# A change to a kernel

A Trainium2 kernel in Tile. Each change is traced through the code before it is run; then its result is given, and at the end why.

## The inputs

From the reference program:

~~~python
D_MODEL = 1024
BATCH = 1
SEQ = 2048
DEPTH = 1
CHUNK = 64
D_CONV = D_MODEL // 4
CONV_WIDTH = 31
REC_DK = 128
REC_DV = 128
D_REC = D_MODEL // 2
REC_HEADS = D_REC // REC_DV
ATT_HEAD_DIM = 64
D_ATT = D_MODEL // 4
ATT_HEADS = D_ATT // ATT_HEAD_DIM
ATT_LEFT_CHUNKS = 8
MAX_REL = 128
D_MIX = D_CONV + D_REC + D_ATT
D_IN = 2 * D_CONV + 4 * D_REC + 3 * D_ATT
D_FF = ((8 * D_MODEL // 3 + 255) // 256) * 256
ALPHA = (2 * DEPTH) ** 0.25
BETA = (8 * DEPTH) ** -0.25
LN_EPS = 1e-5
NEG_BIG = -1e30
TINY = 1e-30
kernel_name = 'hybrid_conformer_hgrn2_chunkattn_deepnorm'
_first_inputs = setup_inputs
_narrow_inputs = setup_inputs
~~~

The reference program's inputs, by name, type and shape:

~~~text
x: float32 [1, 2048, 1024]
c: float32 [1, 1024]
w_ada: float32 [1, 1024, 6144]
b_ada: float32 [1, 6144]
w_in: float32 [1, 1024, 3328]
conv_w: float32 [1, 31, 256]
conv_b: float32 [1, 256]
conv_ln_g: float32 [1, 256]
conv_ln_b: float32 [1, 256]
rec_lower_bound: float32 [1, 512]
rec_norm_g: float32 [1, 128]
rel_bias: float32 [1, 4, 257]
w_out: float32 [1, 1024, 1024]
ln1_g: float32 [1, 1024]
ln1_b: float32 [1, 1024]
ln2_g: float32 [1, 1024]
ln2_b: float32 [1, 1024]
w_ffn_in: float32 [1, 1024, 5632]
w_ffn_out: float32 [1, 2816, 1024]
~~~

## The kernel

This version passes the check below. Parts that the changes do not touch are left out, as marked.

~~~python
from contextlib import ExitStack, contextmanager
import concourse.bass as bass
import concourse.tile as tile
from concourse import mybir
from concourse.masks import make_identity
F32 = mybir.dt.float32
F32R = mybir.dt.float32r
U8 = mybir.dt.uint8
BF16 = mybir.dt.bfloat16
AF = mybir.ActivationFunctionType
ALU = mybir.AluOpType
PSUM = bass.MemoryType.PSUM
P = 128
D = 1024
KT = D // P
Q = 512
NB = Q // P
HALF = 1024
D_IN = 3328
D_FF = 2816
NF = D_FF // P
CONVW = 31
HIST = CONVW - 1
ALPHA = 2.0 ** 0.25
# ... lines 25 to 27 left out
BOOST = 2000
PASSES = ((0, 0), (0, 1), (1, 0))
N_PJ, N_FT, N_TMP, N_XB, N_WRAW, N_W, N_REC, N_G, N_BIAS = 4, 4, 8, 3, 3, 4, 3, 3, 1
# ... lines 31 to 33 left out
C_C = 0
C_BSH1, C_BSC1, C_BSH2, C_BSC2 = 8, 16, 24, 32
# ... lines 36 to 43 left out
R_G1, R_G2, R_LN1G, R_LN1B, R_LN2G, R_LN2B = range(6)
B_AV, B_AG, B_REC, B_RI, B_RG, B_Q, B_K, B_V = 0, 1, 2, 6, 8, 10, 11, 12
@contextmanager
def shifted(tc, delta):
    p = tc.cur_priority
    tc.cur_priority = p + delta
    yield
    tc.cur_priority = p
def hybrid_layer(tc, x, xT, cols, rows, bias, w_ada, w_in, w_out, w_fi, w_fo, out, dbg=None):
    nc = tc.nc
    T = x.shape[0]
    NQ = T // Q
    with ExitStack() as top:
        const = top.enter_context(tc.tile_pool(name="const", bufs=1))
        cs = const.tile([P, NCOL], F32, name="cs")
        nc.sync.dma_start(out=cs, in_=cols)
        ident = const.tile([P, P], F32, name="ident")
        make_identity(nc, ident)
        ones = const.tile([P, P], F32, name="ones")
        nc.gpsimd.memset(ones, 1.0)
        epsc = const.tile([P, 1], F32, name="epsc")
        nc.gpsimd.memset(epsc, EPS)
        cact = const.tile([P, KT], F32, name="cact")
        mod1 = const.tile([P, 16], F32, name="mod1")
        mod2 = const.tile([P, 16], F32, name="mod2")
        h2s = const.tile([P, KT], F32, name="h2s")
        h2b = const.tile([P, KT], F32, name="h2b")
# ... lines 71 to 84 stand in the diff
    x, xT, bias_d, w_ada, w_in, w_out, rows = (env[k] for k in ("x", "xT", "bias", "w_ada", "w_in", "w_out", "rows"))
    ident, ones, epsc, cact = (env[k] for k in ("ident", "ones", "epsc", "cact"))
# ... lines 87 to 97 stand in the diff
        return pa.tile([P, 512], F32, name="xb", tag="xb", bufs=N_XB)
    def chunks(a):
        return a.rearrange("p (c t) -> p c t", t=P)
    def psum(name):
        return pm.tile([P, Q], F32, name=name, tag="pm")
    e0 = pa.tile([P, KT], F32, name="e0")
    c0 = col(C_C, KT)
    nc.scalar.activation(out=e0, in_=c0, func=AF.Abs)
    nc.scalar.activation(out=e0, in_=e0, func=AF.Exp, scale=-1.0)
    nc.scalar.activation(out=e0, in_=e0, func=AF.Ln, bias=1.0)
    nc.vector.scalar_tensor_tensor(out=e0, in0=c0, scalar=0.0, in1=e0, op0=ALU.min, op1=ALU.subtract)
    nc.scalar.activation(out=e0, in_=e0, func=AF.Exp)
    nc.vector.tensor_tensor(out=cact, in0=c0, in1=e0, op=ALU.mult)
    def load_ada(alloc, acc, c0):
        for k2 in range(KT // 2):
            for k in range(2):
                kt = 2 * k2 + k
                st = alloc()
                nc.sync.dma_start(out=st, in_=w_ada[kt * P:(kt + 1) * P, c0:c0 + 512])
                if kt == 0:
                    nc.vector.tensor_scalar(out=acc, in0=st, scalar1=cact[:, 0:1], scalar2=None, op0=ALU.mult)
# ... lines 119 to 136 stand in the diff
        i = nst[0] % 14
        return pa.tile([P, 512], F32, name="ada_w", tag=f"y{'hl'[i % 2]}{1 + i // 2}")
# ... lines 139 to 146 stand in the diff
        pa.tile([P, 4], F32, name=n) for n in ("l0", "l1", "lb", "acol", "omlb", "ccol", "dcol", "ndcol"))
    nc.vector.tensor_tensor(out=l0, in0=lb4, in1=lb4, op=ALU.subtract)
    nc.scalar.activation(out=l0, in_=l0, func=AF.Exp)
    nc.vector.reciprocal(out=l1, in_=l0)
    nc.vector.tensor_tensor(out=l0, in0=l0, in1=l1, op=ALU.mult)
    nc.vector.tensor_tensor(out=lb, in0=l0, in1=l0, op=ALU.subtract)
    nc.vector.tensor_scalar(out=l1, in0=lb, scalar1=TINY, scalar2=2.0 ** 50, op0=ALU.max, op1=ALU.mult)
    nc.scalar.activation(out=acol, in_=l1, func=AF.Ln)
    nc.vector.tensor_scalar(out=acol, in0=acol, scalar1=-50.0 * LN2, scalar2=None, op0=ALU.add)
    nc.vector.tensor_scalar(out=omlb, in0=lb, scalar1=-1.0, scalar2=1.0, op0=ALU.mult, op1=ALU.add)
    nc.scalar.activation(out=ccol, in_=lb, func=AF.Ln, scale=-1.0, bias=1.0)
    nc.vector.tensor_tensor(out=dcol, in0=acol, in1=ccol, op=ALU.subtract)
    nc.vector.tensor_tensor(out=ndcol, in0=ccol, in1=acol, op=ALU.subtract)
# ... lines 160 to 166 stand in the diff
        nc.gpsimd.affine_select(out=pv, in_=pv, compare_op=ALU.is_ge, fill=0.0, base=0,
                                pattern=[[-2 * s, nb], [0, s]], channel_multiplier=1)
        nc.gpsimd.affine_select(out=pv, in_=pv, compare_op=ALU.is_ge, fill=0.0, base=s - 1,
# ... lines 170 to 181 stand in the diff
    state, uhist, kvprev = {}, {}, {}
    def split(src, hi, lo, eng=nc.vector):
        nc.scalar.copy(out=hi, in_=src)
        eng.tensor_tensor(out=lo, in0=src, in1=hi.bitcast(F32), op=ALU.subtract)
    def load_h(q):
# ... lines 187 to 194 stand in the diff
            hts[kt] = (hh, hl)
    def load_w(src, order):
        parts = {}
        for kp in order:
            raw = pa.tile([P, 2, 256], F32, name="wraw", tag="wraw", bufs=N_WRAW)
            nc.sync.dma_start(out=raw, in_=src[:, kp * 2:kp * 2 + 2, :])
            hi = pa.tile([P, 2, 256], F32R, name="whi", tag="whi", bufs=N_W)
            lo = pa.tile([P, 2, 256], F32R, name="wlo", tag="wlo", bufs=N_W)
            split(raw, hi, lo, nc.gpsimd if kp % 2 else nc.vector)
            parts[kp] = (hi, lo)
        return parts
    def proj_f(b):
        with shifted(tc, -BOOST):
            w = load_w(w_in[b], range(4))
        ps = [pj.tile([P, Q], F32, name="pjt", tag="pj") for _ in range(2)]
        for kt in range(KT):
            for j in range(2):
                for n, (a, c) in enumerate(PASSES):
                    nc.tensor.matmul(out=ps[j], lhsT=w[kt // 2][a][:, kt % 2, j * P:(j + 1) * P], rhs=hts[kt][c],
                                     start=(kt == 0 and n == 0), stop=(kt == KT - 1 and n == 2))
        return ps
    def proj_t(wsrc, lhs, order):
        with shifted(tc, -BOOST):
            w = load_w(wsrc, order)
        ps = [pj.tile([P, 2, 256], F32, name="pjt", tag="pj") for _ in range(2)]
        for ko, kp in enumerate(order):
            for k in range(2):
                for tt in range(NB):
                    for n, (a, c) in enumerate(PASSES):
                        nc.tensor.matmul(out=ps[tt // 2][:, tt % 2, :], lhsT=lhs[2 * kp + k][c][:, tt * P:(tt + 1) * P],
                                         rhs=w[kp][a][:, k, :],
                                         start=(ko == 0 and k == 0 and n == 0 and tt % 2 == 0),
                                         stop=(ko == 3 and k == 1 and n == 2 and tt % 2 == 1))
        return ps
    def new_y(i):
        yh = pa.tile([P, Q], F32R, name=f"yh{i}", tag=f"yh{i}")
        yl = pa.tile([P, Q], F32R, name=f"yl{i}", tag=f"yl{i}")
        ys[i] = (yh, yl)
        return yh, yl
    def softlog(z, a, bias=0.0):
        nc.scalar.activation(out=a, in_=z, func=AF.Abs, bias=bias)
        nc.scalar.activation(out=a, in_=a, func=AF.Exp, scale=-1.0)
    def log_sigmoid(z, a):
        softlog(z, a)
        nc.scalar.activation(out=a, in_=a, func=AF.Ln, bias=1.0)
    def conv_front(q):
        gp = proj_f(B_AG)
        sg, us = [], []
        for j in range(2):
            a = front()
            with shifted(tc, -BOOST):
                log_sigmoid(gp[j], a)
                nc.vector.scalar_tensor_tensor(out=a, in0=gp[j], scalar=0.0, in1=a, op0=ALU.min, op1=ALU.subtract)
                nc.scalar.activation(out=a, in_=a, func=AF.Exp)
# ... lines 249 to 262 stand in the diff
        return us
# ... lines 264 to 270 stand in the diff
                if t == 0:
                    nc.vector.tensor_scalar(out=ac, in0=us[j][:, 0:Q], scalar1=col(wc), scalar2=col(C_CONVB + j),
                                            op0=ALU.mult, op1=ALU.add)
                else:
                    nc.vector.scalar_tensor_tensor(out=ac, in0=us[j][:, t:t + Q], scalar=col(wc + t), in1=ac,
                                                   op0=ALU.mult, op1=ALU.add)
                yield accs
        yield accs
    def conv_back(accs):
        mean = psum("mean")
        for j in range(2):
            nc.tensor.matmul(out=mean, lhsT=ones, rhs=accs[j], start=j == 0, stop=j == 1)
        sq = []
        for j in range(2):
            nc.vector.scalar_tensor_tensor(out=accs[j], in0=mean, scalar=-1.0 / 256.0, in1=accs[j],
                                           op0=ALU.mult, op1=ALU.add)
            s = tmp()
            nc.scalar.activation(out=s, in_=accs[j], func=AF.Square)
            sq.append(s)
        var = psum("var")
        for j in range(2):
            nc.tensor.matmul(out=var, lhsT=ones, rhs=sq[j], start=j == 0, stop=j == 1)
        rs = tmp()
        nc.scalar.activation(out=rs, in_=var, func=AF.Ln, scale=1.0 / 256.0, bias=epsc[:, 0:1])
        nc.scalar.activation(out=rs, in_=rs, func=AF.Exp, scale=-0.5)
        for j in range(2):
            ac = accs[j]
            nc.vector.tensor_tensor(out=ac, in0=ac, in1=rs, op=ALU.mult)
            nc.vector.tensor_scalar(out=ac, in0=ac, scalar1=col(C_CLNG + j), scalar2=col(C_CLNB + j),
                                    op0=ALU.mult, op1=ALU.add)
            a = tmp()
            log_sigmoid(ac, a)
            nc.vector.scalar_tensor_tensor(out=a, in0=ac, scalar=0.0, in1=a, op0=ALU.min, op1=ALU.subtract)
            nc.scalar.activation(out=a, in_=a, func=AF.Exp)
            nc.vector.tensor_tensor(out=ac, in0=ac, in1=a, op=ALU.mult)
            split(ac, *new_y(j))
# ... lines 307 to 315 stand in the diff
            nc.vector.scalar_tensor_tensor(out=t, in0=z, scalar=0.0, in1=l, op0=ALU.min, op1=ALU.subtract)
            nc.vector.scalar_tensor_tensor(out=u, in0=z, scalar=0.0, in1=l, op0=ALU.max, op1=ALU.add)
            nc.scalar.copy(out=M[:, :, 64:192], in_=chunks(ps[1]))
        nc.scalar.activation(out=K.rearrange("p c t -> p (c t)"), in_=u, func=AF.Exp, scale=-1.0,
                             bias=ccol[:, h:h + 1])
        softlog(t, l, ndcol[:, h:h + 1])
        nc.scalar.activation(out=l, in_=l, func=AF.Ln, scale=omlb[:, h:h + 1], bias=omlb[:, h:h + 1])
        nc.vector.scalar_tensor_tensor(out=t, in0=t, scalar=dcol[:, h:h + 1], in1=l, op0=ALU.max, op1=ALU.add)
        nc.vector.tensor_tensor_scan(out=Bt.rearrange("p c t -> p (c t)"),
                                     data0=reset.rearrange("p c t -> p (c t)"), data1=t,
                                     initial=0.0, op0=ALU.mult, op1=ALU.add)
# ... lines 327 to 333 stand in the diff
        return V
    def rec_g(hp):
# ... lines 336 to 342 stand in the diff
        return gs
    def rec_head(q, h, kbm, V, G):
        K, B, M = kbm
        V = V[:, :, (h % 2) * P:(h % 2 + 1) * P]
        Kf, Bf = K.rearrange("p c t -> p (c t)"), B.rearrange("p c t -> p (c t)")
        qv = M[:, :, 64:192]
        at = atm[h % 2]
        eb = chunks(tmp())
        nc.scalar.activation(out=eb, in_=B, func=AF.Exp)
        kk = chunks(tmp())
# ... lines 353 to 361 stand in the diff
            nc.tensor.transpose(out=ktp[:, c, :], in_=kk[:, c, :], identity=ident)
        kt = chunks(tmp())
        nc.scalar.copy(out=kt, in_=ktp)
        up = chunks(psum("up"))
# ... lines 366 to 373 stand in the diff
                nc.vector.tensor_copy(out=dst, in_=up[:, 0, :])
                continue
            nc.vector.scalar_tensor_tensor(out=dst, in0=prev if c == 0 else S[:, c, :], scalar=el[:, c:c + 1],
                                           in1=up[:, c, :], op0=ALU.mult, op1=ALU.add)
        state[h] = last
        for s in (64, 32, 16, 8, 4, 2):
            nb = Q // (2 * s)
            Bv = Bf.rearrange("p (b w u) -> p b w u", w=2, u=s)
            Kv = Kf.rearrange("p (b w u) -> p b w u", w=2, u=s)
            dd = tmp().rearrange("p (b w u) -> p b w u", w=2, u=s)
            r = Bv[:, :, 0, s - 1:s]
            nc.gpsimd.tensor_tensor(out=dd, in0=Bv, in1=r.unsqueeze(2).broadcast_to([P, nb, 2, s]), op=ALU.subtract)
            nc.scalar.activation(out=dd[:, :, 0, :], in_=dd[:, :, 0, :], func=AF.Exp, scale=-1.0)
            nc.scalar.activation(out=dd[:, :, 1, :], in_=dd[:, :, 1, :], func=AF.Exp)
            nc.vector.tensor_tensor(out=dd[:, :, 0, :], in0=dd[:, :, 0, :], in1=Kv[:, :, 0, :], op=ALU.mult)
            ddf = dd.rearrange("p b w u -> p (b w u)")
            q4 = qv.rearrange("p c (b w u) -> p c b w u", w=2, u=s)[:, :, :, 1, :]
            d4 = ddf.rearrange("p (c b w u) -> p c b w u", c=NB, w=2, u=s)[:, :, :, 1, :]
            if s == 64:
                nc.vector.tensor_tensor(out=d4[:, :, 0, :], in0=d4[:, :, 0, :], in1=q4[:, :, 0, :], op=ALU.mult)
            else:
                nc.vector.tensor_tensor(out=d4, in0=d4, in1=q4, op=ALU.mult)
# ... lines 396 to 415 left out
        for i in range(2):
# ... lines 417 to 421 left out
            nc.vector.copy_predicated(out=av.rearrange("p c (b w) -> p c b w", w=2)[:, :, :, 1],
                                      mask=masks[1][:, 0:2, :], data=lp[:, :, 0:64])
# ... lines 424 to 445 left out
    def att_front(q):
        ps = proj_f(B_K)
# ... lines 448 to 458 left out
        ps = proj_f(B_Q)
# ... lines 460 to 466 left out
    def attention(q, kvq):
        kc, vc, qs = kvq
        kl, vl = kvprev.get("kv", (None, None))
        bias = {}
        ots = {}
        def scores(hd, i):
            j, hs = hd // 2, slice(64 * (hd % 2), 64 * (hd % 2) + 64)
            if i == 0:
                bt = pa.tile([P, 640], F32, name="bias_t", tag="bias_t", bufs=N_BIAS)
# ... lines 476 to 489 left out
            for bi, (w0, w1) in enumerate(bounds):
                sc = psum("sc")
# ... lines 492 to 509 left out
        def values(hd, i, p, nbk):
# ... lines 511 to 514 left out
            for g0, gn in ((0, min(nbk, 3)), (3, nbk - 3)):
                if gn <= 0:
                    continue
                tp = chunks(psum("tp"))
                for b in range(gn):
                    nc.tensor.transpose(out=tp[:, b, :], in_=p[:, (g0 + b) * P:(g0 + b + 1) * P], identity=ident)
                nc.scalar.copy(out=pT[:, g0:g0 + gn, :], in_=tp[:, 0:gn, :])
            for b in range(nbk):
                g = i + b - (nbk - 1)
                vt = vc if g >= 0 else vl
                nc.tensor.matmul(out=ots[j][hs, i * P:(i + 1) * P], lhsT=vt[:, g % NB, hd * 64:hd * 64 + 64],
                                 rhs=pT[:, b, :], start=b == 0, stop=b == nbk - 1)
            if hd % 2 == 1 and i == NB - 1:
                split(ots[j], *new_y(6 + j))
        units = [(hd, i) for hd in range(4) for i in range(NB)]
        pend = []
        for u in units:
            pend.append(u + scores(*u))
            if len(pend) > ATT_LAG:
                values(*pend.pop(0))
        for a in pend:
            values(*a)
        kvprev["kv"] = (kc, vc)
    def out_proj(q):
        for b in range(4):
            cl = slice(b * 256, (b + 1) * 256)
            g1t = pa.tile([P, 256], F32, name="g1t", tag="g1t", bufs=2)
            nc.sync.dma_start(out=g1t, in_=g1d[:, cl])
            zs = []
            for i in range(2):
                z = xhalf()
                r0 = q * Q + i * 256
                nc.sync.dma_start(out=z.rearrange("p (t c) -> p t c", t=2),
                                  in_=x[r0:r0 + 256, cl].rearrange("(t p) c -> p t c", p=P))
                zs.append(z)
            ps = proj_t(w_out[b], ys, (3, 2, 1, 0))
            for i in range(2):
                z = zs[i].rearrange("p (t c) -> p t c", t=2)
                y = xhalf().rearrange("p (t c) -> p t c", t=2)
                with shifted(tc, -BOOST):
                    nc.vector.tensor_tensor(out=y, in0=ps[i], in1=g1t.unsqueeze(1).broadcast_to([P, 2, 256]),
                                            op=ALU.mult)
                nc.vector.scalar_tensor_tensor(out=z, in0=z, scalar=ALPHA, in1=y, op0=ALU.mult, op1=ALU.add)
                for t in range(2):
                    nc.vector.bn_stats(out=zst[q][:, 2 * i + t, b, :], in_=z[:, t, :])
# ... lines 560 to 583 stand in the diff
        k0 = rec_front(0)
        v0 = rec_v(0)
        g0 = rec_g(0)
        return us, k0, v0, g0
    nxt = fronts_a(0)
    rest = ada_rest()
    for q in range(NQ):
        us, k0, V, G = nxt
        taps = conv_taps(us)
        accs = None
        kbm = k0
        for h in range(4):
            rec_head(q, h, kbm, V, G[h % 2])
            for _ in range(TAPS[h] if h < 3 else 0):
# ... lines 598 to 726 stand in the diff
            for t4 in range(4):
                tt = blk * 4 + t4
# ... lines 729 to 761 stand in the diff
    import numpy as np
    g = {k: np.ascontiguousarray(np.asarray(v)) for k, v in inp.items()}
    x = g["x"][0]
    def c(v):
        return v.reshape(-1, P).T
    ada = g["b_ada"][0].reshape(6, D)
    cw = g["conv_w"][0]
    cols = np.concatenate(
        [c(g["c"][0]), c(ada[0]), c(ada[1]), c(ada[3]), c(ada[4]), c(g["ln1_g"][0]), c(g["ln1_b"][0]),
         cw[:, 0:P].T, cw[:, P:2 * P].T, c(g["conv_b"][0]), c(g["conv_ln_g"][0]), c(g["conv_ln_b"][0]),
         c(g["rec_lower_bound"][0]), c(g["rec_norm_g"][0])], axis=1)
    rows = np.stack([ada[2], ada[5], g["ln1_g"][0], g["ln1_b"][0], g["ln2_g"][0], g["ln2_b"][0]])
    rel = np.arange(640)[None, :] - 512 - np.arange(P)[:, None]
    idx = np.clip(rel, -128, 128) + 128
    bias = g["rel_bias"][0][:, idx].transpose(1, 0, 2)
    wi = g["w_in"][0]
    rq, rf = wi[:, 512:1024].reshape(D, 4, 1, P), wi[:, 1024:1536].reshape(D, 4, 1, P)
    wi = np.concatenate([wi[:, 0:512], np.concatenate([rf, rq], axis=2).reshape(D, D), wi[:, 1536:]], axis=1)
    w_in = wi.reshape(KT, P, D_IN // 256, 256).transpose(2, 1, 0, 3)
    w_out = g["w_out"][0].reshape(KT, P, 4, 256).transpose(2, 1, 0, 3)
    w_fi = g["w_ffn_in"][0].reshape(KT, P, 2, NF, P).transpose(3, 1, 2, 0, 4)
    arr = {"x": x, "xT": x.T, "cols": cols, "rows": rows, "bias": bias, "w_ada": g["w_ada"][0], "w_in": w_in,
           "w_out": w_out, "w_fi": w_fi, "w_fo": g["w_ffn_out"][0]}
    return {k: np.ascontiguousarray(v) for k, v in arr.items()}
def kernel(**inputs):
# ... lines 787 to 791 left out
    for name, a in arr.items():
        arrays[f"in_{name}_dram"] = a
        args.append(nc.dram_tensor(f"in_{name}_dram", a.shape, mybir.dt.from_np(a.dtype), kind="ExternalInput").ap())
    T = arr["x"].shape[0]
    args.append(nc.dram_tensor("out_0_dram", (T, D), F32, kind="ExternalOutput").ap())
# ... lines 797 to 800 left out
~~~

## The check

Each version is built for the chip and then run in the instruction-level simulator with its race detector on. The run must end, and the outputs must be finite and agree with the reference within bounds. A version can fail by a data race, a semaphore race, a deadlock, NaN or inf, wrong values, a read of memory that it has not written, or a refusal by the build. The simulator fills memory that was never written with NaN and refuses most reads of bytes that still belong to an earlier tile. Tile gives a tile its slot at its first write; tiles of one tag take their slots in the order in which the code first writes them, while other ready work may be reordered; a deadlock over slots is found when the kernel is built.

## Change 1, to the kernel above

~~~diff
--- before.py
+++ after.py
@@ -71,14 +71,18 @@
         g1d = tc.dram_tile([P, D], F32, name="g1d")
         g2d = tc.dram_tile([P, D], F32, name="g2d")
         zst = [const.tile([P, NB, 4, 6], F32, name=f"zst{i}") for i in range(NQ)]
-        zd = [tc.dram_tile([P, NB, 256], F32, name=f"zd{i}") for i in range(NQ * 4)]
+        zall = tc.dram_tile([NQ * 4, P, NB, 256], F32, name="zall")
+        zd = [zall[i] for i in range(NQ * 4)]
         def col(i, n=1):
             return cs[:, i:i + n]
         nc.scalar.preload_act_table_set("natural_log_exp_and_others")
-        with ExitStack() as sa:
-            mixer_phase(tc, sa, locals())
-        with ExitStack() as sb:
-            ffn_phase(tc, sb, locals())
+        pj = top.enter_context(tc.tile_pool(name="pj", bufs=N_PJ, space=PSUM))
+        pm = top.enter_context(tc.tile_pool(name="pm", bufs=8 - N_PJ, space=PSUM))
+        env = locals()
+        with ExitStack() as sl:
+            mixer_phase(tc, sl, env)
+        ffn_phase(tc, env)
+        env["pf"].close()
 def mixer_phase(tc, es, env):
     nc = tc.nc
     NQ = env["NQ"]
@@ -87,11 +91,12 @@
     mod1, mod2, h2s, h2b, zst, zd, g1d, g2d = (
         env[k] for k in ("mod1", "mod2", "h2s", "h2b", "zst", "zd", "g1d", "g2d"))
     col = env["col"]
-    pa = es.enter_context(tc.tile_pool(name="pa", bufs=1))
-    pj = es.enter_context(tc.tile_pool(name="pj", bufs=N_PJ, space=PSUM))
-    pm = es.enter_context(tc.tile_pool(name="pm", bufs=8 - N_PJ, space=PSUM))
+    pj, pm = env["pj"], env["pm"]
+    pa = es.enter_context(tc.tile_pool(name="pa", bufs=1, side="left"))
+    rs_ = ExitStack()
+    pr = rs_.enter_context(tc.tile_pool(name="pr", bufs=1, side="right"))
     def front():
-        return pa.tile([P, Q], F32, name="ft", tag="ft", bufs=N_FT)
+        return pr.tile([P, Q], F32, name="ft", tag="ft", bufs=N_FT)
     def tmp(w=Q):
         return pa.tile([P, 640], F32, name="tmp", tag="tmp", bufs=N_TMP)[:, 0:w]
     def xhalf():
@@ -119,18 +124,18 @@
                 else:
                     nc.vector.scalar_tensor_tensor(out=acc, in0=st, scalar=cact[:, kt:kt + 1], in1=acc,
                                                    op0=ALU.mult, op1=ALU.add)
-    def ada_cols(c0, alloc, acc, ps, dst, one, bc):
-        load_ada(alloc, acc, c0)
+    def cols_out(acc, ps, dst, one, bc):
         for j in range(4):
             nc.tensor.matmul(out=ps[:, j:j + 1], lhsT=acc[:, j * P:(j + 1) * P], rhs=ones[:, 0:1],
                              start=True, stop=True)
         nc.vector.scalar_tensor_tensor(out=dst, in0=ps[:, 0:4], scalar=one, in1=col(bc, 4),
                                        op0=ALU.add, op1=ALU.add)
-    def ada_rows(c0, alloc, acc, ps, dst, row):
-        load_ada(alloc, acc, c0)
-        nc.sync.dma_start(out=dst, in_=row.partition_broadcast(P))
+    def rows_out(acc, g, row, dst):
+        nc.sync.dma_start(out=g, in_=row.partition_broadcast(P))
+        ps = pj.tile([P, Q], F32, name="rps", tag="pj")
         nc.tensor.matmul(out=ps, lhsT=ones, rhs=acc, start=True, stop=True)
-        nc.vector.scalar_tensor_tensor(out=dst, in0=ps, scalar=1.0, in1=dst, op0=ALU.add, op1=ALU.add)
+        nc.vector.scalar_tensor_tensor(out=g, in0=ps, scalar=1.0, in1=g, op0=ALU.add, op1=ALU.add)
+        nc.sync.dma_start(out=dst, in_=g)
     nst = [0]
     def early():
         nst[0] += 1
@@ -139,8 +144,10 @@
     for hf in range(2):
         for part in range(2):
             o = part * 8 + hf * 4
-            ada_cols(part * D + hf * 512, early, tmp(), pj.tile([P, Q], F32, name="mps", tag="pj"),
-                     mod1[:, o:o + 4], float(part), (C_BSC1 if part else C_BSH1) + hf * 4)
+            acc = tmp()
+            load_ada(early, acc, part * D + hf * 512)
+            cols_out(acc, pj.tile([P, Q], F32, name="mps", tag="pj"), mod1[:, o:o + 4], float(part),
+                     (C_BSC1 if part else C_BSH1) + hf * 4)
     sh1, sc1 = mod1[:, 0:8], mod1[:, 8:16]
     lb4 = col(C_LB, 4)
     l0, l1, lb, acol, omlb, ccol, dcol, ndcol = (
@@ -160,7 +167,7 @@
     masks = {}
     for s in (16, 8, 4, 2, 1):
         pat = tmp(64)
-        mk = pa.tile([P, NB, 64], U8, name=f"mask{s}")
+        mk = pr.tile([P, NB, 64], U8, name=f"mask{s}")
         nb = 64 // s
         pv = pat.rearrange("p (b u) -> p b u", u=s)
         nc.gpsimd.memset(pat, 1.0)
@@ -170,12 +177,12 @@
                                 pattern=[[2 * s, nb], [0, s]], channel_multiplier=-1)
         nc.gpsimd.tensor_copy(out=mk, in_=pat.unsqueeze(1).broadcast_to([P, NB, 64]))
         masks[s] = mk
-    dmask = pa.tile([P, 2, P], U8, name="dmask")
+    dmask = pr.tile([P, 2, P], U8, name="dmask")
     nc.gpsimd.tensor_copy(out=dmask, in_=ident.unsqueeze(1).broadcast_to([P, 2, P]))
-    reset = pa.tile([P, NB, P], BF16, name="reset")
+    reset = pr.tile([P, NB, P], BF16, name="reset")
     nc.gpsimd.memset(reset, 1.0)
     nc.gpsimd.memset(reset[:, :, 0:1], 0.0)
-    atm = [pa.tile([P, NB, P], F32, name=f"atm{i}") for i in range(2)]
+    atm = [pr.tile([P, NB, P], F32, name=f"atm{i}") for i in range(2)]
     for a in atm:
         nc.gpsimd.memset(a, 0.0)
     hts, ys = {}, {}
@@ -187,8 +194,8 @@
         for kt in range(KT):
             xt = front()
             nc.sync.dma_start(out=xt, in_=xT[kt * P:(kt + 1) * P, q * Q:(q + 1) * Q])
-            hh = pa.tile([P, Q], F32R, name=f"hh{kt}", tag=f"hh{kt}")
-            hl = pa.tile([P, Q], F32R, name=f"hl{kt}", tag=f"hl{kt}")
+            hh = pr.tile([P, Q], F32R, name=f"hh{kt}", tag=f"hh{kt}")
+            hl = pr.tile([P, Q], F32R, name=f"hl{kt}", tag=f"hl{kt}")
             nc.vector.tensor_scalar(out=xt, in0=xt, scalar1=sc1[:, kt:kt + 1], scalar2=sh1[:, kt:kt + 1],
                                     op0=ALU.mult, op1=ALU.add)
             split(xt, hh, hl)
@@ -249,14 +256,14 @@
             sg.append(a)
         vp = proj_f(B_AV)
         for j in range(2):
-            u = pa.tile([P, HIST + Q], F32, name=f"u{j}", tag=f"u{j}")
+            u = pr.tile([P, HIST + Q], F32, name=f"u{j}", tag=f"u{j}")
             if q == 0:
                 nc.vector.memset(u[:, 0:HIST], 0.0)
             else:
                 nc.vector.tensor_copy(out=u[:, 0:HIST], in_=uhist[j])
             with shifted(tc, -BOOST):
                 nc.vector.tensor_tensor(out=u[:, HIST:], in0=vp[j], in1=sg[j], op=ALU.mult)
-            uh = pa.tile([P, HIST], F32, name=f"uh{j}", tag=f"uh{j}", bufs=2)
+            uh = pr.tile([P, HIST], F32, name=f"uh{j}", tag=f"uh{j}", bufs=2)
             nc.vector.tensor_copy(out=uh, in_=u[:, Q:Q + HIST])
             uhist[j] = uh
             us.append(u)
@@ -264,7 +271,7 @@
     def conv_taps(us):
         accs = []
         for j in range(2):
-            ac = pa.tile([P, Q], F32, name="cacc", tag=f"cacc{j}")
+            ac = pr.tile([P, Q], F32, name="cacc", tag=f"cacc{j}")
             accs.append(ac)
             wc = C_CONVW + j * CONVW
             for t in range(CONVW):
@@ -307,9 +314,9 @@
     def rec_front(h):
         ps = proj_f(B_REC + h)
         z = ps[0]
-        K = pa.tile([P, NB, P], F32, name="recK", tag="recK", bufs=N_REC)
-        Bt = pa.tile([P, NB, P], F32, name="recB", tag="recB", bufs=N_REC)
-        M = pa.tile([P, NB, 192], F32, name="recM", tag="recM", bufs=N_REC)
+        K = pr.tile([P, NB, P], F32, name="recK", tag="recK", bufs=N_REC)
+        Bt = pr.tile([P, NB, P], F32, name="recB", tag="recB", bufs=N_REC)
+        M = pr.tile([P, NB, 192], F32, name="recM", tag="recM", bufs=N_REC)
         with shifted(tc, -BOOST):
             l, t, u = front(), front(), front()
             log_sigmoid(z, l)
@@ -327,7 +334,7 @@
         return K, Bt, M
     def rec_v(hp):
         vp = proj_t(w_in[B_RI + hp], hts, range(4))
-        V = pa.tile([P, NB, 256], F32, name="recV", tag="recV", bufs=2)
+        V = pr.tile([P, NB, 256], F32, name="recV", tag="recV", bufs=2)
         with shifted(tc, -BOOST):
             for i in range(2):
                 nc.scalar.copy(out=V[:, 2 * i:2 * i + 2, :], in_=vp[i])
@@ -336,7 +343,7 @@
         gp = proj_f(B_RG + hp)
         gs = []
         for j in range(2):
-            G = pa.tile([P, Q], F32, name="recG", tag="recG", bufs=N_G)
+            G = pr.tile([P, Q], F32, name="recG", tag="recG", bufs=N_G)
             with shifted(tc, -BOOST):
                 nc.scalar.copy(out=G, in_=gp[j])
             gs.append(G)
@@ -353,9 +360,9 @@
         nc.gpsimd.tensor_tensor(out=kk, in0=B[:, :, P - 1:P].broadcast_to([P, NB, P]), in1=B, op=ALU.subtract)
         nc.scalar.activation(out=kk, in_=kk, func=AF.Exp)
         nc.vector.tensor_tensor(out=kk, in0=kk, in1=K, op=ALU.mult)
-        el = pa.tile([P, NB], F32, name="recel", tag="recel", bufs=2)
+        el = pr.tile([P, NB], F32, name="recel", tag="recel", bufs=2)
         nc.vector.tensor_copy(out=el, in_=eb[:, :, P - 1])
-        qe = pa.tile([P, NB, P], F32, name="recqe", tag="recqe")
+        qe = pr.tile([P, NB, P], F32, name="recqe", tag="recqe")
         nc.vector.tensor_tensor(out=qe, in0=eb, in1=qv, op=ALU.mult)
         ktp = chunks(psum("ktp"))
         for c in range(NB):
@@ -366,8 +373,8 @@
         for c in range(NB):
             nc.tensor.matmul(out=up[:, c, :], lhsT=kt[:, c, :], rhs=V[:, c, :], start=True, stop=True)
         prev = state.get(h)
-        S = pa.tile([P, NB, P], F32, name="recS", tag="recS")
-        last = pa.tile([P, P], F32, name=f"recL{h}", tag=f"recL{h}", bufs=2)
+        S = pr.tile([P, NB, P], F32, name="recS", tag="recS")
+        last = pr.tile([P, P], F32, name=f"recL{h}", tag=f"recL{h}", bufs=2)
         for c in range(NB):
             dst = S[:, c + 1, :] if c < NB - 1 else last
             if c == 0 and prev is None:
@@ -560,24 +567,28 @@
                 nc.sync.dma_start(out=zd[q * 4 + b][:, 2 * i:2 * i + 2, :], in_=z)
     def ada_rest():
         for b in range(2):
-            g = tmp()
-            ada_rows(2 * D + b * 512, xhalf, tmp(), psum("rps"), g, rows[R_G1, b * 512:b * 512 + 512])
-            nc.sync.dma_start(out=g1d[:, b * 512:b * 512 + 512], in_=g)
-        yield
+            acc = xhalf()
+            load_ada(xhalf, acc, 2 * D + b * 512)
+            yield
+            g = xhalf()
+            rows_out(acc, g, rows[R_G1, b * 512:b * 512 + 512], g1d[:, b * 512:b * 512 + 512])
         for part in range(2):
             for hf in range(2):
+                acc = xhalf()
+                load_ada(xhalf, acc, (3 + part) * D + hf * 512)
+                yield
                 o = part * 8 + hf * 4
-                ada_cols((3 + part) * D + hf * 512, xhalf, tmp(), psum("mps"), mod2[:, o:o + 4], float(part),
+                cols_out(acc, pj.tile([P, Q], F32, name="mps", tag="pj"), mod2[:, o:o + 4], float(part),
                          (C_BSC2 if part else C_BSH2) + hf * 4)
-            yield
         nc.vector.tensor_tensor(out=h2s, in0=mod2[:, 8:16], in1=col(C_LN1G, KT), op=ALU.mult)
         nc.vector.tensor_tensor(out=h2b, in0=mod2[:, 8:16], in1=col(C_LN1B, KT), op=ALU.mult)
         nc.vector.tensor_tensor(out=h2b, in0=h2b, in1=mod2[:, 0:8], op=ALU.add)
         for b in range(2):
-            g = tmp()
-            ada_rows(5 * D + b * 512, xhalf, tmp(), psum("rps"), g, rows[R_G2, b * 512:b * 512 + 512])
-            nc.sync.dma_start(out=g2d[:, b * 512:b * 512 + 512], in_=g)
-        yield
+            acc = xhalf()
+            load_ada(xhalf, acc, 5 * D + b * 512)
+            yield
+            g = xhalf()
+            rows_out(acc, g, rows[R_G2, b * 512:b * 512 + 512], g2d[:, b * 512:b * 512 + 512])
     def fronts_a(q):
         load_h(q)
         us = conv_front(q)
@@ -598,129 +609,117 @@
                 accs = next(taps, accs)
             if h == 2:
                 conv_back(accs)
-            if q == 0:
-                next(rest, None)
             if h < 3:
                 kbm = rec_front(h + 1)
             if h == 1:
                 V = rec_v(1)
                 G = rec_g(1)
+            if h in (0, 2):
+                next(rest, None)
         kvq = att_front(q)
+        if q + 1 == NQ:
+            rs_.close()
         attention(q, kvq)
         if q + 1 < NQ:
             nxt = fronts_a(q + 1)
         out_proj(q)
-def layer_norm(tc, pool, z, epsc):
+        if q + 1 == NQ:
+            for _ in rest:
+                pass
+            pf = ExitStack()
+            env["pf"] = pf
+            env["p1"] = pf.enter_context(tc.tile_pool(name="p1", bufs=1, side="right"))
+            ffn_prologue(tc, env)
+def split_hl(nc, src, hi, lo):
+    nc.scalar.copy(out=hi, in_=src)
+    nc.vector.tensor_tensor(out=lo, in0=src, in1=hi.bitcast(F32), op=ALU.subtract)
+def h2_block(tc, env, pool, q, key):
     nc = tc.nc
-    st = pool.tile([P, 2, 6], F32, name="bnst", tag="bnst", bufs=2)
-    for i in range(2):
-        nc.vector.bn_stats(out=st[:, i, :], in_=z[:, i * 512:(i + 1) * 512])
-    mv = pool.tile([P, 2], F32, name="bnmv", tag="bnmv", bufs=2)
-    nc.vector.bn_aggr(out=mv, in_=st)
-    rs = pool.tile([P, 1], F32, name="bnrs", tag="bnrs", bufs=2)
-    nc.scalar.activation(out=rs, in_=mv[:, 1:2], func=AF.Ln, bias=epsc[:, 0:1])
-    nc.scalar.activation(out=rs, in_=rs, func=AF.Exp, scale=-0.5)
-    nc.vector.tensor_scalar(out=z, in0=z, scalar1=mv[:, 0:1], scalar2=rs[:, 0:1], op0=ALU.subtract, op1=ALU.mult)
-def ffn_phase(tc, es, env):
-    nc = tc.nc
-    T = env["T"]
-    rows, w_fi, w_fo, out = (env[k] for k in ("rows", "w_fi", "w_fo", "out"))
-    ident, epsc, h2s, h2b, zst, zd = (env[k] for k in ("ident", "epsc", "h2s", "h2b", "zst", "zd"))
-    NT = HALF // P
-    pb = es.enter_context(tc.tile_pool(name="pb", bufs=1))
-    pi = es.enter_context(tc.tile_pool(name="pi", bufs=4, space=PSUM))
-    po = es.enter_context(tc.tile_pool(name="po", bufs=4, space=PSUM))
-    def split(src, hi, lo, eng=None):
-        nc.scalar.copy(out=hi, in_=src)
-        nc.vector.tensor_tensor(out=lo, in0=src, in1=hi.bitcast(F32), op=ALU.subtract)
-    g2 = pb.tile([P, D], F32, name="g2")
-    norms = []
-    for q in range(T // Q):
-        mv = pb.tile([P, 4, 2], F32, name=f"zmv{q}")
+    p1, pm, ident, h2s, h2b = (env[k] for k in ("p1", "pm", "ident", "h2s", "h2b"))
+    sc, nb = env["norms"][q]
+    for k2 in range(4):
+        st = p1.tile([P, 4, 256], F32, name="xst", tag="xst", bufs=2)
+        nc.sync.dma_start(out=st, in_=env["zd"][q * 4 + k2])
+        for t4 in range(4):
+            nc.vector.tensor_scalar(out=st[:, t4, :], in0=st[:, t4, :], scalar1=sc[:, t4:t4 + 1],
+                                    scalar2=nb[:, t4:t4 + 1], op0=ALU.mult, op1=ALU.add)
+        for k in range(2):
+            kt = 2 * k2 + k
+            tp = pm.tile([P, 512], F32, name="tp", tag="pm")
+            for t4 in range(4):
+                nc.tensor.transpose(out=tp[:, t4 * P:(t4 + 1) * P], in_=st[:, t4, k * P:(k + 1) * P], identity=ident)
+            h = p1.tile([P, 512], F32, name="h2", tag="ftmp", bufs=3)
+            nc.scalar.activation(out=h, in_=tp, func=AF.Identity, scale=h2s[:, kt:kt + 1], bias=h2b[:, kt:kt + 1])
+            hh = pool.tile([P, 512], F32R, name="h2h", tag=f"h2h{key}_{kt}")
+            hl = pool.tile([P, 512], F32R, name="h2l", tag=f"h2l{key}_{kt}")
+            split_hl(nc, h, hh, hl)
+            env["h2t"][key, kt] = (hh, hl)
+def load_fi(tc, env, f):
+    nc, p1 = tc.nc, env["p1"]
+    ws = []
+    with shifted(tc, -BOOST):
+        for gu in range(2):
+            raw = p1.tile([P, KT, P], F32, name="fraw", tag="fraw", bufs=2)
+            nc.sync.dma_start(out=raw, in_=env["w_fi"][f, :, gu])
+            hi = p1.tile([P, KT, P], F32R, name="fhi", tag="fhi", bufs=4)
+            lo = p1.tile([P, KT, P], F32R, name="flo", tag="flo", bufs=4)
+            split_hl(nc, raw, hi, lo)
+            ws.append((hi, lo))
+    return ws
+def ffn_in(tc, env, ws, blk):
+    nc, p1 = tc.nc, env["p1"]
+    ps = []
+    for gu in range(2):
+        pt = env["pj"].tile([P, 512], F32, name="pi", tag="pj")
+        for kt in range(KT):
+            for n, (a, c) in enumerate(PASSES):
+                nc.tensor.matmul(out=pt, lhsT=ws[gu][a][:, kt, :], rhs=env["h2t"][blk, kt][c],
+                                 start=(kt == 0 and n == 0), stop=(kt == KT - 1 and n == 2))
+        ps.append(pt)
+    a = p1.tile([P, 512], F32, name="act", tag="ftmp", bufs=3)
+    nc.scalar.activation(out=a, in_=ps[0], func=AF.Silu)
+    nc.vector.tensor_tensor(out=a, in0=ps[1], in1=a, op=ALU.mult)
+    ah = p1.tile([P, 512], F32R, name="ah", tag="ah", bufs=3)
+    al = p1.tile([P, 512], F32R, name="al", tag="al", bufs=3)
+    split_hl(nc, a, ah, al)
+    return ah, al
+def ffn_prologue(tc, env):
+    nc, p1 = tc.nc, env["p1"]
+    norms = env["norms"] = []
+    for q in range(env["NQ"]):
+        mv = p1.tile([P, 4, 2], F32, name=f"zmv{q}")
         for t in range(4):
-            nc.vector.bn_aggr(out=mv[:, t, :], in_=zst[q][:, t])
-        rs = pb.tile([P, 4], F32, name=f"zrs{q}")
-        nb = pb.tile([P, 4], F32, name=f"znb{q}")
-        nc.scalar.activation(out=rs, in_=mv[:, :, 1], func=AF.Ln, bias=epsc[:, 0:1])
+            nc.vector.bn_aggr(out=mv[:, t, :], in_=env["zst"][q][:, t])
+        rs = p1.tile([P, 4], F32, name=f"zrs{q}")
+        nb = p1.tile([P, 4], F32, name=f"znb{q}")
+        nc.scalar.activation(out=rs, in_=mv[:, :, 1], func=AF.Ln, bias=env["epsc"][:, 0:1])
         nc.scalar.activation(out=rs, in_=rs, func=AF.Exp, scale=-0.5)
         nc.vector.scalar_tensor_tensor(out=nb, in0=mv[:, :, 0], scalar=-1.0, in1=rs, op0=ALU.mult, op1=ALU.mult)
         norms.append((rs, nb))
-    for half in range(T // HALF):
-        hts, yac = {}, []
+        if q == 0:
+            env["h2t"] = {}
+            h2_block(tc, env, p1, 0, 0)
+            env["wf"] = [load_fi(tc, env, f) for f in range(2)]
+            env["aa"] = [ffn_in(tc, env, w, 0) for w in env["wf"]]
+def ffn_phase(tc, env):
+    nc = tc.nc
+    rows, w_fo, out, zd = (env[k] for k in ("rows", "w_fo", "out", "zd"))
+    epsc, norms, p1, pm, h2t = (env[k] for k in ("epsc", "norms", "p1", "pm", "h2t"))
+    NT = HALF // P
+    p2 = env["pf"].enter_context(tc.tile_pool(name="p2", bufs=1, side="left"))
+    g2 = p2.tile([P, D], F32, name="g2")
+    nc.sync.dma_start(out=g2, in_=env["g2d"])
+    def load_fo(f):
         with shifted(tc, -BOOST):
-            for blk in range(2):
-                sc, nb = norms[half * 2 + blk]
-                for k2 in range(4):
-                    st = pb.tile([P, 4, 256], F32, name="xst", tag="xst", bufs=2)
-                    nc.sync.dma_start(out=st, in_=zd[(half * 2 + blk) * 4 + k2])
-                    for t4 in range(4):
-                        nc.scalar.activation(out=st[:, t4, :], in_=st[:, t4, :], func=AF.Identity,
-                                             scale=sc[:, t4:t4 + 1], bias=nb[:, t4:t4 + 1])
-                    for k in range(2):
-                        kt = 2 * k2 + k
-                        tp = po.tile([P, 512], F32, name="tp", tag="po")
-                        for t4 in range(4):
-                            nc.tensor.transpose(out=tp[:, t4 * P:(t4 + 1) * P], in_=st[:, t4, k * P:(k + 1) * P],
-                                                identity=ident)
-                        h = pb.tile([P, 512], F32, name="h2", tag="tmp", bufs=3)
-                        nc.scalar.activation(out=h, in_=tp, func=AF.Identity, scale=h2s[:, kt:kt + 1],
-                                             bias=h2b[:, kt:kt + 1])
-                        hh = pb.tile([P, 512], F32R, name="h2h", tag=f"h2h{blk}_{kt}")
-                        hl = pb.tile([P, 512], F32R, name="h2l", tag=f"h2l{blk}_{kt}")
-                        split(h, hh, hl)
-                        hts[blk, kt] = (hh, hl)
-        if half == 0:
-            nc.sync.dma_start(out=g2, in_=env["g2d"])
-        ga = pb.tile([P, D], F32, name="ga", tag="rowa")
-        ba = pb.tile([P, D], F32, name="ba", tag="rowb")
-        nc.sync.dma_start(out=ga, in_=rows[R_LN1G].partition_broadcast(P))
-        nc.sync.dma_start(out=ba, in_=rows[R_LN1B].partition_broadcast(P))
-        nc.vector.tensor_scalar(out=ga, in0=ga, scalar1=ALPHA, scalar2=None, op0=ALU.mult)
-        nc.vector.tensor_scalar(out=ba, in0=ba, scalar1=ALPHA, scalar2=None, op0=ALU.mult)
-        for tt in range(NT):
-            ya = pb.tile([P, D], F32, name=f"ya{tt}", tag=f"ya{tt}")
-            qi = half * 2 + tt // 4
-            for b in range(4):
-                nc.sync.dma_start(out=ya[:, b * 256:(b + 1) * 256], in_=zd[qi * 4 + b][:, tt % 4, :])
-            sc, nb = norms[qi]
-            nc.scalar.activation(out=ya, in_=ya, func=AF.Identity, scale=sc[:, tt % 4:tt % 4 + 1],
-                                 bias=nb[:, tt % 4:tt % 4 + 1])
-            nc.gpsimd.tensor_tensor(out=ya, in0=ya, in1=ga, op=ALU.mult)
-            nc.gpsimd.tensor_tensor(out=ya, in0=ya, in1=ba, op=ALU.add)
-            yac.append(ya)
-        def load_f(f):
-            with shifted(tc, -BOOST):
-                ws = []
-                for gu in range(2):
-                    raw = pb.tile([P, KT, P], F32, name="fraw", tag="fraw", bufs=2)
-                    nc.sync.dma_start(out=raw, in_=w_fi[f, :, gu])
-                    hi = pb.tile([P, KT, P], F32R, name="fhi", tag="fhi", bufs=4)
-                    lo = pb.tile([P, KT, P], F32R, name="flo", tag="flo", bufs=4)
-                    split(raw, hi, lo)
-                    ws.append((hi, lo))
-                wo = pb.tile([P, D], F32, name="oraw", tag="oraw", bufs=2)
-                nc.sync.dma_start(out=wo, in_=w_fo[f * P:(f + 1) * P, :])
-                nc.gpsimd.tensor_tensor(out=wo, in0=wo, in1=g2, op=ALU.mult)
-                woh = pb.tile([P, D], F32R, name="ohi", tag="ohi", bufs=2)
-                wol = pb.tile([P, D], F32R, name="olo", tag="olo", bufs=2)
-                split(wo, woh, wol)
-            return ws, woh, wol
-        def ffn_in(ws, blk):
-            ps = []
-            for gu in range(2):
-                pt = pi.tile([P, 512], F32, name="pi", tag="pi")
-                for kt in range(KT):
-                    for n, (a, c) in enumerate(PASSES):
-                        nc.tensor.matmul(out=pt, lhsT=ws[gu][a][:, kt, :], rhs=hts[blk, kt][c],
-                                         start=(kt == 0 and n == 0), stop=(kt == KT - 1 and n == 2))
-                ps.append(pt)
-            a = pb.tile([P, 512], F32, name="act", tag="tmp", bufs=3)
-            nc.scalar.activation(out=a, in_=ps[0], func=AF.Silu)
-            nc.vector.tensor_tensor(out=a, in0=ps[1], in1=a, op=ALU.mult)
-            ah = pb.tile([P, 512], F32R, name="ah", tag="ah", bufs=3)
-            al = pb.tile([P, 512], F32R, name="al", tag="al", bufs=3)
-            split(a, ah, al)
-            return ah, al
+            wo = p2.tile([P, D], F32, name="oraw", tag="oraw", bufs=2)
+            nc.sync.dma_start(out=wo, in_=w_fo[f * P:(f + 1) * P, :])
+            nc.gpsimd.tensor_tensor(out=wo, in0=wo, in1=g2, op=ALU.mult)
+            woh = p2.tile([P, D], F32R, name="ohi", tag="ohi", bufs=2)
+            wol = p2.tile([P, D], F32R, name="olo", tag="olo", bufs=2)
+            split_hl(nc, wo, woh, wol)
+        return woh, wol
+    for half in range(env["T"] // HALF):
+        yac = []
         def ffn_out(aa, wo, blk):
             ah, al = aa
             woh, wol = wo
@@ -729,33 +728,65 @@
                 tsl = slice(t4 * P, (t4 + 1) * P)
                 for dh in range(2):
                     dsl = slice(dh * 512, dh * 512 + 512)
-                    pt = po.tile([P, 512], F32, name="po", tag="po")
+                    pt = pm.tile([P, 512], F32, name="po", tag="pm")
                     nc.tensor.matmul(out=pt, lhsT=ah[:, tsl], rhs=woh[:, dsl], start=True, stop=False)
                     nc.tensor.matmul(out=pt, lhsT=ah[:, tsl], rhs=wol[:, dsl], start=False, stop=False)
                     nc.tensor.matmul(out=pt, lhsT=al[:, tsl], rhs=woh[:, dsl], start=False, stop=True)
                     nc.vector.tensor_tensor(out=yac[tt][:, dsl], in0=yac[tt][:, dsl], in1=pt, op=ALU.add)
+        def row_tile(i, tag):
+            t = p2.tile([P, D], F32, name="row", tag=tag)
+            nc.sync.dma_start(out=t, in_=rows[i].partition_broadcast(P))
+            return t
         def finish(blk):
             for t4 in range(4):
-                tt = blk * 4 + t4
-                layer_norm(tc, pb, yac[tt], epsc)
-                nc.vector.tensor_tensor(out=yac[tt], in0=yac[tt], in1=lg, op=ALU.mult)
-                nc.gpsimd.tensor_tensor(out=yac[tt], in0=yac[tt], in1=lbr, op=ALU.add)
-                r0 = half * HALF + tt * P
-                nc.sync.dma_start(out=out[r0:r0 + P, :], in_=yac[tt])
+                z = yac[blk * 4 + t4]
+                st = p2.tile([P, 2, 6], F32, name="bnst", tag="bnst", bufs=4)
+                for i in range(2):
+                    nc.vector.bn_stats(out=st[:, i, :], in_=z[:, i * 512:(i + 1) * 512])
+                mv = p2.tile([P, 2], F32, name="bnmv", tag="bnmv", bufs=4)
+                nc.vector.bn_aggr(out=mv, in_=st)
+                rs = p2.tile([P, 2], F32, name="bnrs", tag="bnrs", bufs=4)
+                nc.scalar.activation(out=rs[:, 0:1], in_=mv[:, 1:2], func=AF.Ln, bias=epsc[:, 0:1])
+                nc.scalar.activation(out=rs[:, 0:1], in_=rs[:, 0:1], func=AF.Exp, scale=-0.5)
+                nc.vector.scalar_tensor_tensor(out=rs[:, 1:2], in0=mv[:, 0:1], scalar=-1.0, in1=rs[:, 0:1],
+                                               op0=ALU.mult, op1=ALU.mult)
+                nc.scalar.activation(out=z, in_=z, func=AF.Identity, scale=rs[:, 0:1], bias=rs[:, 1:2])
+                nc.vector.tensor_tensor(out=z, in0=z, in1=lg, op=ALU.mult)
+                nc.gpsimd.tensor_tensor(out=z, in0=z, in1=lbr, op=ALU.add)
+                r0 = half * HALF + (blk * 4 + t4) * P
+                nc.sync.dma_start(out=out[r0:r0 + P, :], in_=z)
+        with shifted(tc, -BOOST):
+            if half > 0:
+                h2_block(tc, env, p1, half * 2, 0)
+            h2_block(tc, env, p2, half * 2 + 1, 1)
+        ga, ba = row_tile(R_LN1G, "rowa"), row_tile(R_LN1B, "rowb")
+        nc.vector.tensor_scalar(out=ga, in0=ga, scalar1=ALPHA, scalar2=None, op0=ALU.mult)
+        nc.vector.tensor_scalar(out=ba, in0=ba, scalar1=ALPHA, scalar2=None, op0=ALU.mult)
+        for tt in range(NT):
+            ya = p2.tile([P, D], F32, name=f"ya{tt}", tag=f"ya{tt}")
+            qi = half * 2 + tt // 4
+            nc.sync.dma_start(out=ya.rearrange("p (b c) -> p b c", b=4),
+                              in_=env["zall"][qi * 4:qi * 4 + 4, :, tt % 4, :].rearrange("b p c -> p b c"))
+            sc, nb = norms[qi]
+            nc.scalar.activation(out=ya, in_=ya, func=AF.Identity, scale=sc[:, tt % 4:tt % 4 + 1],
+                                 bias=nb[:, tt % 4:tt % 4 + 1])
+            nc.vector.tensor_tensor(out=ya, in0=ya, in1=ga, op=ALU.mult)
+            nc.gpsimd.tensor_tensor(out=ya, in0=ya, in1=ba, op=ALU.add)
+            yac.append(ya)
         lg = lbr = None
         for f0 in range(0, NF, 2):
-            wts = [load_f(f0), load_f(f0 + 1)]
+            early = half == 0 and f0 == 0
+            wf = env["wf"] if early else [load_fi(tc, env, f0 + i) for i in range(2)]
+            wo = [load_fo(f0 + i) for i in range(2)]
             if f0 == NF - 2:
-                lg = pb.tile([P, D], F32, name="lg", tag="rowa")
-                lbr = pb.tile([P, D], F32, name="lbr", tag="rowb")
-                nc.sync.dma_start(out=lg, in_=rows[R_LN2G].partition_broadcast(P))
-                nc.sync.dma_start(out=lbr, in_=rows[R_LN2B].partition_broadcast(P))
+                lg, lbr = row_tile(R_LN2G, "rowa"), row_tile(R_LN2B, "rowb")
+            if early or f0 == NF - 2:
                 order = [(0, 0), (1, 0), (0, 1), (1, 1)]
             else:
                 order = [(0, 0), (0, 1), (1, 0), (1, 1)]
             for i, blk in order:
-                aa = ffn_in(wts[i][0], blk)
-                ffn_out(aa, wts[i][1:], blk)
+                aa = env["aa"][i] if early and blk == 0 else ffn_in(tc, env, wf[i], blk)
+                ffn_out(aa, wo[i], blk)
                 if f0 == NF - 2 and i == 1:
                     finish(blk)
 def layout(inp):
~~~

### Trace

1. The hunks in order.
- Top level: `zall` is one DRAM tile of [16, 128, 4, 256] when `T` = 2048 (`NQ` = 4), and `zd[i]` becomes a slice of it. PSUM pools `pj` (4 banks) and `pm` (4 banks) now span both phases. `env` is one shared dict.
- `mixer_phase`: `pa` goes on side left; a new `pr` on side right has its own `ExitStack`. `ft`, `hh/hl`, the masks, `reset`, `atm`, `u`, `uh`, `cacc`, `rec*` move to `pr`.
- `ada_cols`/`ada_rows` are split into `load_ada` plus `cols_out`/`rows_out`; the accumulator and `g` move from `tmp()` to `xhalf()`, and the PSUM from `pm` to `pj`.
- `ada_rest` yields between the load and the output of each 512-column group.
- Main loop: `next(rest, None)` goes from every `h` of `q == 0` to `h in (0, 2)` of every `q`. `rs_.close()` runs before the last attention; `rest` is drained and the FFN prologue issued after the last `out_proj`.
- FFN: pools `p1` (right) and `p2` (left), helper functions, one strided load of `ya`, and `finish` normalising on the scalar engine.

2. Names in `env`. `env = locals()` is taken after `pj`, `pm`, `zall` and `zst` exist. `norms`, `h2t`, `wf`, `aa`, `p1` and `pf` are stored by `mixer_phase` or `ffn_prologue` before `ffn_phase(tc, env)` reads them. In `ffn_prologue`, `norms` is the same list object as `env["norms"]`, and `norms.append((rs, nb))` precedes `h2_block(tc, env, p1, 0, 0)`, so `env["norms"][0]` exists.

3. Shapes of `zall`. `zall[qi*4:qi*4+4, :, tt % 4, :]` is [4, 128, 256]; rearranged it is [128, 4, 256], which matches `ya` viewed as `p b c`. The partition stays dim 0 on the SBUF side, and the last dim is 256 contiguous floats. Writes go through `zd[q * 4 + b]`, the same bytes.

4. `finish` on ScalarE: `scale=rs[:, 0:1]`, `bias=rs[:, 1:2]` with `rs[:, 1:2]` = -mean·rs gives (z - mean)·rs, the old formula. Each [P, 1] operand is fp32 in SBUF, as the engine takes.

5. FFN space. `p1`: h2 key 0 is 32 KiB, `xst` 8, `ftmp` 6, `fraw` 8, `fhi`+`flo` 32, `ah`+`al` 12, so about 98. `p2`: `g2` 4, `oraw/ohi/olo` 24, h2 key 1 32, `ya` 32, rows 8, so about 100. Adding `const` lands near but under the roughly 208 KiB that the Trainium skill's SBUF page gives as usable; `NCOL` is left out, so the exact sum cannot be formed. The sum for `pa` cannot be formed either.

6. PSUM. `cols_out` writes four one-column matmuls, each with `start=True`, in one bank. As the skill's PSUM page states, a first matmul clears bits over the bank, not data, and none of the four accumulates later, so the earlier columns survive.

7. The generator, by hand. The first loop of `ada_rest` is `acc = xhalf()`, `load_ada(...)`, `yield`, `g = xhalf()`, `rows_out(...)`.
- Call 1 (`q` = 0, `h` = 0): loads b = 0 and stops at the yield.
- Call 2 (`q` = 0, `h` = 2): `rows_out` for b = 0 writes `g1d[:, 0:512]`; then loads b = 1 and stops at the yield, with `acc` of b = 1 live.
- Call 3 (`q` = 1, `h` = 0): `rows_out` for b = 1 writes `g1d[:, 512:1024]`.

Between calls 2 and 3 the code issues `att_front(0)`, `attention(0)`, `fronts_a(1)` and `out_proj(0)`. No printed line there calls `next(rest)`.

8. Does `out_proj(0)` find its gate rows? `nc.sync.dma_start(out=g1t, in_=g1d[:, cl])` with b = 2 reads columns 512:768, and with b = 3 columns 768:1024. Their only writer is call 3, later in program order, so nothing has written them. In the old code the first call did both halves before its yield. This is a read of unwritten DRAM.

9. Tag `xb` has `N_XB` = 3 slots. Inside `load_ada`, first trip: `st` of kt = 0 is written by DMA (slot A), then `acc` by `tensor_scalar` (slot B), then `st` of kt = 1 (slot C), kt = 2 into A once the step that reads it is done, and so on up to kt = 7. Two slots rotate for `st`, one is held by `acc`. Call 2's `g` likewise needs one slot beside the held `acc`. The loads themselves fit.

10. Now `out_proj(0)`, b = 0, with `acc` of b = 1 still holding one slot. `z` for i = 0 and i = 1 are both written by DMA from `x` before any `y`: the other two slots. Then `y = xhalf()` for i = 0 is first written by `tensor_tensor(out=y, in0=ps[i], ...)` and wants a fourth slot. Which of the three can be freed?
- `z` of i = 0 is last read by `dma_start(out=zd[...], in_=z)`, after `scalar_tensor_tensor(out=z, ..., in1=y)`, which needs `y`.
- `z` of i = 1 needs its own later `y`.
- `acc` is last read by `nc.tensor.matmul(out=ps, lhsT=ones, rhs=acc, ...)` in call 3.

11. Could that matmul be pulled ahead, since it needs no `xb` slot itself? Its `ps` has tag `pj`, 4 slots, first written in code order. Before it come the eight `pjt` tiles of `out_proj(0)` (two per b) and those of `rec_front(1)` in `q` = 1. The two of b = 0 are released only after the `y` writes read `ps[i]`; b = 1 takes the other two, and they are read by its own `y` tiles, later in `xb` order. So b = 2 gets no bank and `rps` stands behind it. The circle is: `y` waits for `acc`'s slot, `acc` for the `rps` matmul, `rps` for a `pj` slot, that slot for `y`. The -BOOST priority on the `y` write does not make a slot.

12. Can hidden lines break it? The left-out attention lines cannot release `acc`, because its last accessor is in call 3. The constants line with `N_XB` = 3 is printed and not in the diff. Further uses of `xb` would only add pressure.

13. Other places, briefly. `rs_.close()` precedes the last `attention`; `ys` and the `kvq` returned by `att_front` are read after it. `new_y` allocates from `pa`; the lines allocating `kc`, `vc`, `qs` are left out and no diff line moves them. `p1` opens on the right after `pr` closed there, and Tile's release tracking covers the reuse. The drain after the last `out_proj` finishes the eighth group before `ffn_phase` loads `g2d`.

14. Weighing. Two faults stand: the slot circle of steps 10 and 11, and the unwritten half of `g1d` in step 8. The circle does not depend on a favourable schedule and is met while the kernel is scheduled in the build, before any simulated read of `g1d` can occur. The forecast is a deadlock over the `xb` slots at the build; were that absent, the read of unwritten `g1d` would come next.

Verdict before the run: it deadlocks (chance of passing: 3 in 100).

### Result

The version deadlocked.

~~~text
DeadlockException: Deadlock detected!
Tile g1t_3419 (needed by I-3420, InstDMACopy from kernel.py::549) is waiting for a slot of tag 'g1t' (without tag= or offset=, a tile's tag is its name) of pool 'pa' (bufs=2); all of that tag's slots are held by g1t_3139, g1t_3279.
Tile bias_t_5303 (needed by I-5304, InstDMACopy from kernel.py::483) is waiting for a slot of tag 'bias_t' (without tag= or offset=, a tile's tag is its name) of pool 'pa' (bufs=1); all of that tag's slots are held by bias_t_5198.
Tile xb_3267 (needed by I-3268, InstTensorTensor from kernel.py::562) is waiting for a slot of tag 'xb' (without tag= or offset=, a tile's tag is its name) of pool 'pa' (bufs=3); all of that tag's slots are held by xb_1848, xb_3141, xb_3143.
Tile pjt_3449 (needed by I-3451, InstMatmult from kernel.py::231) is waiting for a slot of tag 'pj' of pool 'pj' (bufs=4); all of that tag's slots are held by pjt_3169, pjt_3170, pjt_3309, pjt_3310.
Tile whi_3567 (needed by I-3569, InstTensorCopy from kernel.py::191) is waiting for a slot of tag 'whi' (without tag= or offset=, a tile's tag is its name) of pool 'pa' (bufs=4); all of that tag's slots are held by whi_3427, whi_3433, whi_3439, whi_3445.
Tile wraw_3583 (needed by I-3584, InstDMACopy from kernel.py::207) is waiting for a slot of tag 'wraw' (without tag= or offset=, a tile's tag is its name) of pool 'pa' (bufs=3); all of that tag's slots are held by wraw_3565, wraw_3571, wraw_3577.
Tile yh2_3838 (needed by I-3840, InstTensorCopy from kernel.py::191) is waiting for a slot of tag 'yh2' (without tag= or offset=, a tile's tag is its name) of pool 'pa' (bufs=1); all of that tag's slots are held by yh2_945.
If the tiles on a line above must be live at the same time, raise bufs= for their tag or give some of them another tag.
  line 828, in kernel: with tile.TileContext(nc, schedule_with_timeline_sim=True) as tc:
~~~

## Trying a fix

Steps 10 and 11 found it: xb_1848 is the held `acc`, xb_3141 and xb_3143 the `z` tiles, xb_3267 the `y`; pjt_3169 to pjt_3310 fill `pj`. A repair must output each group before `out_proj`, which also cures step 8.

~~~diff
--- before.py
+++ after.py
@@ -573,4 +573,5 @@
             g = xhalf()
             rows_out(acc, g, rows[R_G1, b * 512:b * 512 + 512], g1d[:, b * 512:b * 512 + 512])
+            yield
         for part in range(2):
             for hf in range(2):
@@ -581,4 +582,5 @@
                 cols_out(acc, pj.tile([P, Q], F32, name="mps", tag="pj"), mod2[:, o:o + 4], float(part),
                          (C_BSC2 if part else C_BSH2) + hf * 4)
+                yield
         nc.vector.tensor_tensor(out=h2s, in0=mod2[:, 8:16], in1=col(C_LN1G, KT), op=ALU.mult)
         nc.vector.tensor_tensor(out=h2b, in0=mod2[:, 8:16], in1=col(C_LN1B, KT), op=ALU.mult)
@@ -590,4 +592,5 @@
             g = xhalf()
             rows_out(acc, g, rows[R_G2, b * 512:b * 512 + 512], g2d[:, b * 512:b * 512 + 512])
+            yield
     def fronts_a(q):
         load_h(q)
@@ -615,6 +618,5 @@
                 V = rec_v(1)
                 G = rec_g(1)
-            if h in (0, 2):
-                next(rest, None)
+            next(rest, None)
         kvq = att_front(q)
         if q + 1 == NQ:
~~~

Each group now takes two calls, load at `h` 0 or 2 and output at `h` 1 or 3. Sixteen calls serve eight groups; before each `out_proj` two groups are complete, no `acc` is held, and both halves of `g1d` are written before `out_proj(0)`. No tile or pool grows. The risk is a second fault in the rearranged pools or FFN, which the build's deadlock hid; a pass is the likelier outcome. Chance of passing: 83 in 100.

The patched version passed the check.

The pass agrees with the count that with two calls per group no `acc` crosses `out_proj` and both halves of `g1d` are written first; the patched version was not run on a chip. It cures the fault for the check, giving up a load held open across attention. "must output each group before `out_proj`" is too strong: only the two `g1d` groups must; a later `acc` could stay held in a slot that `out_proj` does not need, in another tag or as a fourth `xb` slot, if room for it is made in SBUF. No hunk was tested alone.

## Why change 1 failed

The rule that decides the case is Tile's: a tile gets its slot at its first write and holds it until its last use, and tiles of one tag are first written in the order of the code. The old `ada_rest` took its accumulators from `tmp()` and finished each group with no yield between load and matmul, so no `xb` slot was held across `out_proj`. Both `g1d` halves were written in the first call.

On a chip. The build stops while the instructions are being ordered, so no program exists and nothing reaches a chip.

The trace in hindsight. The forecast was right. Steps 7, 10 and 11 decided it, and the message bears out the slot counts of steps 10 and 11.

Step 1 is false in "the accumulator and `g` move from `tmp()` to `xhalf()`, and the PSUM from `pm` to `pj`": that holds only in `ada_rest`; the early columns keep `acc = tmp()` and already used `pj`.

Steps 5, 12 and 13 touched left-out lines, and step 12's conclusion is borne out by the message.

The second fault, step 8's unwritten `g1d[:, 512:1024]`, was never reached by a run, since the build stopped first. The patched version lacks it: four calls in `q` = 0 put both `rows_out` before `out_proj(0)`.

To carry over. When a change moves a tile's last read behind other code, as the new yield does here, count the slots of that tile's tag in everything issued before that read, and check that the releasing instruction does not itself queue behind those waiters in another tag. Check too that whatever the intervening code reads was written by then.
